# A change to a kernel

A Trainium2 kernel in raw Bass. Each change is traced through the code before it is run; then its result is given, and at the end why.

## The inputs

From the reference program:

~~~python
D_MODEL = 1024
BATCH = 1
SEQ = 1024
DEPTH = 1
DEC_BATCH = 8
DEC_SEQ = 16
PAST_LEN = 1024
CHUNK = 64
HEAD_DIM = 64
WINDOW = 128
WIN_CHUNKS = WINDOW // CHUNK
WIN_ROWS = WIN_CHUNKS * CHUNK
BAND = (WIN_CHUNKS + 1) * CHUNK
A_HEADS = 8
A_KV_HEADS = 2
A_GROUP = A_HEADS // A_KV_HEADS
A_WIDTH = A_HEADS * HEAD_DIM
A_KV_COLS = A_KV_HEADS * HEAD_DIM
B_HEADS = 4
B_V_DIM = 2 * HEAD_DIM
B_WIDTH = B_HEADS * B_V_DIM
B_QK_COLS = B_HEADS * 2 * HEAD_DIM
MIX_WIDTH = A_WIDTH + B_WIDTH
PLE_DIM = 256
Q_BLOCK = 128
NORM_EPS = 1e-6
SUBLN_EPS = 1e-5
NEG_INF = -1e30
IN_SIZES = (A_WIDTH, A_KV_COLS, A_KV_COLS, A_WIDTH, B_QK_COLS, B_QK_COLS, B_WIDTH, B_WIDTH)
IN_COLS = sum(IN_SIZES)
SPLIT_AT = tuple(int(c) for c in np.cumsum(IN_SIZES)[:-1])
kernel_name = 'hymba_swa_sink_diffattn_alibi_streaming_step'
_drawn_inputs = setup_inputs
def setup_inputs(seed: int = 0) -> dict:
    key = jax.random.key(seed)
    ks = jax.random.split(key, 24)
    f = jnp.float32
    n = lambda k, shape, s=1.0: (jax.random.normal(k, shape, f) * s).astype(f)
    return {
        'x_prompt': n(ks[0], (BATCH, SEQ, D_MODEL)),
        'x_sample': n(ks[1], (DEC_BATCH, DEC_SEQ, D_MODEL)),
        'cache_a_k': n(ks[2], (DEPTH, DEC_BATCH, WIN_ROWS, A_KV_HEADS, HEAD_DIM)),
        'cache_a_v': n(ks[3], (DEPTH, DEC_BATCH, WIN_ROWS, A_KV_HEADS, HEAD_DIM)),
        'cache_b_k': n(ks[4], (DEPTH, DEC_BATCH, PAST_LEN, B_HEADS, 2 * HEAD_DIM)),
        'cache_b_v': n(ks[5], (DEPTH, DEC_BATCH, PAST_LEN, B_HEADS, B_V_DIM)),
        'p_prompt': n(ks[6], (DEPTH, BATCH, SEQ, PLE_DIM)),
        'p_sample': n(ks[7], (DEPTH, DEC_BATCH, DEC_SEQ, PLE_DIM)),
        'pre_norm_g': 1.0 + n(ks[8], (DEPTH, D_MODEL), 0.05),
        'post_norm_g': 1.0 + n(ks[9], (DEPTH, D_MODEL), 0.05),
        'w_in': n(ks[10], (DEPTH, D_MODEL, IN_COLS), D_MODEL ** -0.5),
        'a_sinks': n(ks[11], (DEPTH, A_HEADS), 0.5),
        'b_lambda_q1': n(ks[12], (DEPTH, HEAD_DIM), 0.1),
        'b_lambda_k1': n(ks[13], (DEPTH, HEAD_DIM), 0.1),
        'b_lambda_q2': n(ks[14], (DEPTH, HEAD_DIM), 0.1),
        'b_lambda_k2': n(ks[15], (DEPTH, HEAD_DIM), 0.1),
        'b_subln_g': 1.0 + n(ks[16], (DEPTH, B_V_DIM), 0.05),
        'w_out': n(ks[17], (DEPTH, MIX_WIDTH, D_MODEL), MIX_WIDTH ** -0.5),
        'w_gate': n(ks[18], (DEPTH, D_MODEL, D_MODEL), D_MODEL ** -0.5),
        'w_ple': n(ks[19], (DEPTH, PLE_DIM, D_MODEL), PLE_DIM ** -0.5),
        'ple_norm_g': 1.0 + n(ks[20], (DEPTH, D_MODEL), 0.05),
    }
def setup_inputs(seed=0):
    import zlib
    import numpy as np
    out = dict(_drawn_inputs(seed))
    spreads = {}
    factors = {'a_sinks': 5.123, 'b_lambda_q2': 8.0, 'ple_norm_g': 3.191}
    for name, (base, spread) in spreads.items():
        noise = np.random.default_rng([zlib.crc32(name.encode()), seed]).standard_normal(out[name].shape)
        drawn = base * np.exp(spread * noise) if base else spread * noise
        out[name] = __import__('jax').numpy.asarray(drawn.astype(out[name].dtype))
    for name, factor in factors.items():
        out[name] = (out[name] * factor).astype(out[name].dtype)
    return out
~~~

## The kernel

This version passes the check below. Parts that the changes do not touch are left out, as marked.

~~~python
from contextlib import ExitStack
import numpy as np
import concourse.bass as bass
from concourse import mybir
F32 = mybir.dt.float32
F32R = mybir.dt.float32r
ALU = mybir.AluOpType
ACT = mybir.ActivationFunctionType
AX_X = mybir.AxisListType.X
P = 128
D = 1024
KT = D // P
SEQ = 1024
NT = SEQ // P
DEC = 8
DSEQ = 16
TOK = SEQ + DEC * DSEQ
TT = TOK // P
NCH = 3
RUN = TOK // NCH
PAST = 1024
CHUNK = 64
NCHUNK = SEQ // CHUNK
BAND = 3 * CHUNK
WIN = 2 * CHUNK
HD = 64
AG = 4
BH = 4
PLE = 256
PKT = PLE // P
ROWS = 5 * P
LAMBDA_INIT = 0.2
EPS = 1e-6
SUB_EPS = 1e-5
MASKED = -1e30
HIGHEST = 3e38
SCALE = HD ** -0.5
NZ = 8
# ... lines 39 to 41 left out
G_KV = NZ // 2
G_Q = G_KV + NKV
G_IN = NB_IN // 2
def wait(eng, sem, value):
    if not isinstance(value, int) or value > 0:
        eng.wait_ge(sem, value)
# ... lines 48 to 59 left out
    first = 0
    for last, steps in pieces:
# ... lines 62 to 71 left out
        first = last
    for extra in range(most):
        tick(end, extra)
def stages(eng, last, period, steps):
    pipeline(eng, [lag for lag, _ in steps], [(last, [step for _, step in steps])], period)
def encoder_step(nc, xT, pT, w_in, w_out, w_gate, w_ple, gains, lam_in, sinks, tables,
                 kb_cache, vb_cache, ka_cache, va_cache, yT, kT_out, vT_out, rolled_k, rolled_v):
    z_dram = nc.dram_tensor("z_scratch", [NZ, P, TOK], F32, kind="Internal").ap()
    vnew_dram = nc.dram_tensor("v_new_scratch", [DEC * DSEQ, ROWS], F32, kind="Internal").ap()
    with ExitStack() as whole:
        qo = whole.enter_context(nc.sbuf_tensor("qo", [P, 8, TOK], F32))
        consts = whole.enter_context(nc.sbuf_tensor("consts", [P, 2 * P], F32))
        ident = consts[:, 0:P]
        ones = consts[:, P:2 * P]
        gain = whole.enter_context(nc.sbuf_tensor("gain", [P, gains.shape[1]], F32))
        g_pre, g_post, g_ple, g_sub = gain[:, 0:8], gain[:, 8:16], gain[:, 16:24], gain[:, 24:25]
        w_slot = [whole.enter_context(nc.sbuf_tensor(name, [P, KT, P], dtype))
                  for name, dtype in (("w_raw", F32), ("w_hi", F32R), ("w_lo", F32R))]
        with ExitStack() as attention:
            kT = attention.enter_context(nc.sbuf_tensor("kT", [P, 5, TOK], F32))
            v_tok = attention.enter_context(nc.sbuf_tensor("v_tok", [P, TT, ROWS], F32))
# ... lines 93 to 103 stand in the diff
class Maker:
    def __init__(self, nc, ctx, phase):
        self.nc, self.ctx, self.phase = nc, ctx, phase
    def sb(self, name, shape, dtype=F32):
        return self.ctx.enter_context(self.nc.sbuf_tensor(f"{self.phase}_{name}", shape, dtype))
    def ps(self, name, shape):
        return self.ctx.enter_context(self.nc.psum_tensor(f"{self.phase}_{name}", shape, F32))
    def sem(self, name):
        return self.ctx.enter_context(self.nc.semaphore(f"{self.phase}_{name}"))
class Rsqrt:
    STEPS = 5
    def __init__(self, mk, name, rows, cols, width, eps, places=None):
        if places is None:
            places = [mk.sb(f"{name}_{what}", [rows, cols])[:] for what in ("mean", "root", "guess", "rstd")]
        self.v, self.s, self.y, self.out = places
        self.by_dve = mk.sem(name + "_dve")
        self.by_act = mk.sem(name + "_act")
        self.width, self.eps = width, eps
    def mean(self, dve, total):
        dve.tensor_scalar(self.v, total, 1.0 / self.width, self.eps, ALU.mult, ALU.add).then_inc(self.by_dve, 1)
    def scalar(self, act, before=0):
        act.wait_ge(self.by_dve, self.STEPS * before + 1)
        act.activation(self.s, self.v, ACT.Sqrt).then_inc(self.by_act, 1)
    def invert(self, dve, before=0):
# ... lines 128 to 139 left out
    def vector(self, dve, total, before=0):
# ... lines 141 to 147 left out
    own = [mk.sb(name, [P, KT, P], dtype) for name, dtype in (("w_raw1", F32), ("w_hi1", F32R), ("w_lo1", F32R))]
# ... lines 149 to 153 left out
def project(nc, xT, w_in, gains, tables, z_dram, vnew_dram, kT_out, vT_out,
            ka_cache, va_cache, rolled_k, rolled_v, qo, kT, v_tok, consts, gain, w_slot, diff_q):
    ident, ones, g_pre = consts[:, 0:P], consts[:, P:2 * P], gain[:, 0:8]
    with ExitStack() as ctx:
        mk = Maker(nc, ctx, "in")
# ... lines 159 to 164 left out
        half = rms
        diag = total
        norm = Rsqrt(mk, "norm", P, TT, D, EPS, [tmp[0][:, i * TT:(i + 1) * TT] for i in range(4)])
# ... lines 168 to 173 left out
        stored = [mk.sem(f"stored{s}") for s in range(2)]
# ... lines 175 to 248 left out
            def gate(g, r):
                act.wait_ge(evacuated, 2 * g + r + 1)
                wait(act, stored[r], 16 * g)
                act.activation(squares[r][:], tmp[r][:], ACT.Sigmoid).then_inc(sigmoid, 1)
# ... lines 253 to 330 left out
        def _(dve):
# ... lines 332 to 363 left out
            def out_kv(g, r):
# ... lines 365 to 369 left out
                else:
                    if isinstance(g, int) and g == G_KV:
                        dve.wait_ge(silu, NZ)
                    else:
                        dve.wait_ge(v_turned, 3 * (g - G_KV))
                        dve.wait_ge(stored[1], 16 * g)
                    to = tmp[1][:]
                dve.tensor_tensor(by_runs(to), acc_runs(r), by_runs(rms[:]), ALU.mult).then_inc(evacuated, 1)
            def out_q(g, r):
                dve.wait_ge(product, 2 * g + r + 1)
                dve.scalar_tensor_tensor(out=by_runs(qo[:, 2 * (g - G_Q) + r, :]), in0=acc_runs(r), scalar=-SCALE,
                                         in1=by_runs(rms[:]), op0=ALU.mult, op1=ALU.mult).then_inc(evacuated, 1)
# ... lines 382 to 388 stand in the diff
        self.bias_b, self.bias_a = mk.sb("bias_b", [P, PAST + DSEQ]), mk.sb("bias_a", [P, WIN + DSEQ])
        self.pick = mk.sb("pick", [P, P])
# ... lines 391 to 398 stand in the diff
        self.neg_lam, self.tables, self.sinks = neg_lam, tables, sinks
        self.caches = kb_cache, ka_cache, vb_cache, va_cache, vnew_dram
    def load_tables(self, sp):
        for dst, src in ((self.band, self.tables["band"]), (self.sink, self.sinks)):
            sp.dma_start(dst[:], src).then_inc(self.band_in, 16)
        for dst, name in ((self.bias_b, "sample_b"), (self.bias_a, "sample_a"), (self.pick, "pick"),
                          (self.is_map, "is_map")):
            sp.dma_start(dst[:], self.tables[name]).then_inc(self.sample_in, 16)
    def load_keys(self, sp, item, r):
        sp.dma_start(self.kb[r][:], self.caches[0][item]).then_inc(self.kb_in[r], 16)
        sp.dma_start(self.ka[r][:], self.caches[1][item]).then_inc(self.kb_in[r], 16)
# ... lines 410 to 416 stand in the diff
    out = mk.sb("neg_lambda", [P, 1])
    arrived, by_dve, by_act = mk.sem("lam_in"), mk.sem("lam_dve"), mk.sem("lam_act")
    def load(sp):
        sp.dma_start(vec[:], lam_in).then_inc(arrived, 16)
    def vector(dve):
        dve.wait_ge(arrived, 16)
        dve.tensor_tensor(vec[:, 0:4:2, :], vec[:, 0:4:2, :], vec[:, 1:4:2, :], ALU.mult).then_inc(by_dve, 1)
# ... lines 424 to 426 left out
        dve.tensor_scalar(exps[:, 0:1], exps[:, 0:1], LAMBDA_INIT, None, ALU.add).then_inc(by_dve, 1)
# ... lines 428 to 434 left out
class DiffQ:
    def __init__(self, nc, ctx, qo, lam_in, tables):
        mk = Maker(nc, ctx, "diff_q")
        self.strip, self.strip_in = mk.sb("strip", [P, SEQ]), mk.sem("strip_in")
        self.tables = tables
        self.neg_lam, self.load_lambda, self.lambda_vector, self.lambda_scalar = neg_lambda(mk, lam_in)
        self.slot = [[mk.sb(f"slot{p}{m}", [P, P]) for m in range(2)] for p in range(2)]
        self.zeroed, self.ready, self.qo = mk.sem("zeroed"), mk.sem("ready"), qo
    def load(self, sp):
        self.load_lambda(sp)
        sp.dma_start(self.strip[:], self.tables["strip"]).then_inc(self.strip_in, 16)
# ... lines 446 to 449 left out
    def place(self, pool, h, t):
        for m in range(2):
            rows = slice(m * HD, (m + 1) * HD)
            pool.tensor_copy(self.slot[t % 2][m][rows, :],
                             self.qo[rows, BH + h, t * P:(t + 1) * P]).then_inc(self.ready, 1)
class WindowQ:
    def __init__(self, nc, ctx, qo):
        mk = Maker(nc, ctx, "window_q")
        self.slot = [mk.sb(f"slot{p}", [P, AG, P]) for p in range(2)]
        self.zeroed, self.ready, self.qo = mk.sem("zeroed"), mk.sem("ready"), qo
# ... lines 460 to 462 left out
    def place(self, pool, item, r):
        for m in range(2):
            rows, cols = slice(m * HD, (m + 1) * HD), slice(m * CHUNK, (m + 1) * CHUNK)
            pool.tensor_copy(self.slot[r][rows, :, cols],
                             self.qo[rows, 0:AG, bass.ds(item * CHUNK, CHUNK)]).then_inc(self.ready, 1)
# ... lines 468 to 495 stand in the diff
        inv = [mk.sb(f"inv{p}", [P, 2]) for p in range(4)]
        coef = mk.sb("coef", [P, 1])
        waited = mk.sb("waited", [P, 4])
        neg_lam, strip = ahead.neg_lam, diff_q.strip
        score = [mk.ps(f"score{m}", [P, SEQ]) for m in range(2)]
        blocks = mk.ps("blocks", [P, 2, 512])
        mixed = [mk.ps(f"mixed{p}", [P, 512]) for p in range(2)]
        scored, biased = mk.sem("scored"), mk.sem("biased")
        exp_done, inv_done = mk.sem("exp_done"), mk.sem("inv_done")
        coef_done, weighted = mk.sem("coef_done"), mk.sem("weighted")
        block_ready, block_out = mk.sem("block_ready"), mk.sem("block_out")
        av_done, o_done, stripped = mk.sem("av_done"), mk.sem("o_done"), mk.sem("stripped")
# ... lines 508 to 516 left out
        def _(pool):
            def place(h, t):
                if isinstance(h, int) and h == 0 and t < 2:
                    return
                pool.wait_ge(scored, 2 * (8 * h + t) - 2)
                diff_q.place(pool, h, t)
# ... lines 523 to 528 stand in the diff
        @block.tensor
        def _(pe):
            def scores(h, t):
                for m in range(2):
                    pe.wait_ge(q_ready, 2 * (8 * h + t) + m + 1)
                    wait(pe, biased, 2 * (8 * h + t) + m - 1)
# ... lines 535 to 538 left out
                    last.then_inc(scored, 1)
            def turn(h, t):
# ... lines 541 to 550 left out
            def average(h, t):
                pe.wait_ge(block_out, PER_HEAD * h + banks_before[t + 1])
                wait(pe, o_done, 8 * h + t - 1)
                for k in range(t + 1):
                    last = pe.matmul(mixed[t % 2][:, 0:P], turned[t % 2][:, k, :], v_tok[:, k, bass.ds((h + 1) * P, P)],
                                     start=(k == 0), stop=(k == t))
                last.then_inc(av_done, 1)
# ... lines 558 to 591 left out
            def take(h, t):
                dve.wait_ge(av_done, 8 * h + t + 1)
                dve.tensor_scalar(o[:, 8 * h + t, :], mixed[t % 2][:, 0:P], inv[t % 4][:, 0:1], None,
                                  ALU.mult).then_inc(o_done, 1)
# ... lines 596 to 617 left out
def window_prompt(nc, ahead, window_q, sample_q, diff_o, qo, kT, v_tok, ident, g_sub):
    NORM = NCHUNK // 4
    with ExitStack() as ctx:
        mk = Maker(nc, ctx, "win")
# ... lines 622 to 624 left out
        prob = [mk.sb(f"prob{p}", [P, AG, 2 * P]) for p in range(2)]
        turned = [mk.sb(f"turned{p}", [P, 2, AG * P]) for p in range(2)]
        o = [mk.sb(f"o{p}", [P, AG, P]) for p in range(2)]
        top = [mk.sb(f"top{p}", [P, AG]) for p in range(2)]
        nmax = [mk.sb(f"nmax{p}", [P, AG]) for p in range(2)]
        over = [mk.sb(f"over{p}", [P, AG]) for p in range(2)]
        sink_e = [mk.sb(f"sink_e{p}", [P, AG]) for p in range(2)]
        norm = [mk.sb(f"norm{p}", [P, AG]) for p in range(2)]
        den = [mk.sb(f"den{p}", [P, AG]) for p in range(2)]
        inv = [mk.sb(f"inv{p}", [P, AG]) for p in range(2)]
# ... lines 635 to 640 left out
        score = mk.ps("score", [P, 2, 512])
        blocks = mk.ps("blocks", [P, 2, 512])
        mixed = mk.ps("mixed", [P, 512])
        o_turn = mk.ps("o_turn", [P, 512])
        d_turn = mk.ps("d_turn", [P, 512])
        padded, nsink_done, scored = mk.sem("padded"), mk.sem("nsink_done"), mk.sem("scored")
        biased, max_ready, over_done = mk.sem("biased"), mk.sem("max_ready"), mk.sem("over_done")
        exp_done, den_done, inv_done = mk.sem("exp_done"), mk.sem("den_done"), mk.sem("inv_done")
        block_ready, out_act, out_dve = mk.sem("block_ready"), mk.sem("out_act"), mk.sem("out_dve")
        av_done, o_done, o_turned, o_out = mk.sem("av_done"), mk.sem("o_done"), mk.sem("o_turned"), mk.sem("o_out")
        d_squared, d_summed, d_scaled = mk.sem("d_squared"), mk.sem("d_summed"), mk.sem("d_scaled")
        d_turned, d_out, gain_done = mk.sem("d_turned"), mk.sem("d_out"), mk.sem("gain_done")
        def seen(g, r):
            if isinstance(g, int) and g == 0:
                return P, CHUNK * (r + 1)
            return CHUNK * r, BAND
# ... lines 657 to 664 stand in the diff
                pool.memset(prob[p][:, :, (1 - p) * BAND:(1 - p) * BAND + CHUNK], 0.0).then_inc(padded, 1)
            pool.wait_ge(padded, 2)
            def place(g, r):
                if isinstance(g, int) and g == 0:
                    return
                pool.wait_ge(scored, 2 * g + r - 1)
                window_q.place(pool, 2 * g + r, r)
            stages(pool, NCHUNK // 2, 2, [(0, place)])
            pool.wait_ge(window_q.ready, 2 * NCHUNK)
            sample_q.zero(pool)
            pool.wait_ge(sample_q.zeroed, 4)
# ... lines 676 to 753 left out
            def clear(g, r):
                item = 2 * g + r
                dve.wait_ge(block_ready, item + 1)
                dve.tensor_copy(turned[r][:, 1, :], blocks[:, 1, :]).then_inc(out_dve, 1)
            def take(g, r):
                item = 2 * g + r
                dve.wait_ge(av_done, item + 1)
                wait(dve, o_turned, item - 1)
                dve.tensor_tensor(o[r][:], mixed[:].rearrange("p (h c) -> p h c", h=AG),
                                  inv[r][:, :, None].to_broadcast([P, AG, P]), ALU.mult).then_inc(o_done, 1)
# ... lines 764 to 782 left out
        def _(act):
            def exponent(g, r):
                item = 2 * g + r
                col, n = seen(g, r)
                act.wait_ge(over_done, item + 1)
                for h in range(AG):
                    act.activation(prob[r][:, h, col:col + n], prob[r][:, h, col:col + n], ACT.Exp, scale=-1.0,
                                   bias=nmax[r][:, h:h + 1], accum_out=norm[r][:, h:h + 1]).then_inc(exp_done, 1)
                act.activation(sink_e[r][:], over[r][:], ACT.Exp).then_inc(exp_done, 1)
            def clear(g, r):
                item = 2 * g + r
                act.wait_ge(block_ready, item + 1)
                if isinstance(g, int) and g == 0:
                    act.nop().then_inc(out_act, 1)
                else:
                    act.activation(turned[r][:, 0, :], blocks[:, 0, :], ACT.Copy).then_inc(out_act, 1)
# ... lines 799 to 810 left out
            def store_diff(g, r):
# ... lines 812 to 815 left out
                act.activation(qo[:, BH + g - NORM, 512 * r:512 * r + 512], d_turn[:], ACT.Copy,
                               scale=gain_sub[:]).then_inc(d_out, 1)
            def root_diff(g, r):
                if isinstance(g, int) and g == NORM and r == 0:
                    sub.scalar(act)
            pipeline(act, (1, 0, 3, 0, 1, 2), [
                (NORM, (clear, exponent, store_o, square_diff, None, None)),
                (2 * NORM, (clear, exponent, store_o, None, root_diff, store_diff))], 2)
            act.wait_ge(o_out, 2 * NCHUNK)
# ... lines 825 to 948 stand in the diff
            dve.tensor_scalar(nsink[:], ahead.sink[:, AG:AG + 1], -1.0, None, ALU.mult).then_inc(rows_done, 1)
# ... lines 950 to 1030 stand in the diff
    with ExitStack() as ctx:
        mk = Maker(nc, ctx, "mrg")
        a_hi, a_lo = mk.sb("a_hi", [P, KT, TOK], F32R), mk.sb("a_lo", [P, KT, TOK], F32R)
        mix = mk.sb("mix", [P, KT, TOK])
        x = qo
# ... lines 1036 to 1052 left out
        gain_done, gated, a_hi_done, a_lo_done = mk.sem("gain_done"), mk.sem("gated"), mk.sem("a_hi_done"), mk.sem("a_lo_done")
# ... lines 1054 to 1276 left out
        def _(dve):
# ... lines 1278 to 1339 left out
            for j in range(NB):
# ... lines 1341 to 1343 left out
                for n in range(1 if j < NB - 1 else NCH):
# ... lines 1345 to 1347 left out
                    dve.tensor_tensor(y, y, gate, ALU.mult).then_inc(ple_gated, 1)
                    dve.wait_ge(ple_gated, j + 1 + n)
                    dve.tensor_tensor(y, y, part(x[:, j, :]), ALU.add).then_inc(y_done, 1)
def _slopes(n):
    return 2.0 ** (-8.0 * np.arange(1, n + 1) / n)
def _tables():
    row = np.arange(P)
    eye = np.eye(P)
    dist = np.abs(row[:, None] + SEQ - P - np.arange(SEQ)[None, :])
    strip = _slopes(BH)[0] * dist
    strip[:CHUNK, SEQ - CHUNK:] = -MASKED * 64
    rel = np.abs((row % CHUNK)[:, None] + WIN - np.arange(BAND)[None, :])
    slope_a = _slopes(2 * AG).reshape(2, AG)
# ... lines 1361 to 1367 stand in the diff
                sample_b=sample_b, sample_a=sample_a, pick=pick, is_map=np.stack([1 - second, second], 1))
    return {k: np.ascontiguousarray(v, dtype=np.float32) for k, v in made.items()}
def _blocks(w, columns):
    picked = w[:, columns]
    k = w.shape[0] // P
# ... lines 1373 to 1375 left out
def kernel(**inputs):
# ... lines 1377 to 1391 left out
    sinks = np.concatenate([np.repeat(sink.reshape(2, AG), CHUNK, 0), np.repeat(sink, DSEQ)[:, None]], 1)
# ... lines 1393 to 1399 left out
        kb_cache=f["cache_b_k"][0].transpose(0, 3, 2, 1),
        vb_cache=f["cache_b_v"][0].reshape(DEC, PAST // P, P, BH * P).transpose(0, 2, 1, 3),
        ka_cache=f["cache_a_k"][0].reshape(DEC, WIN, P).transpose(0, 2, 1),
        va_cache=f["cache_a_v"][0].reshape(DEC, WIN, P),
    )
    arrays = {k: np.ascontiguousarray(v) for k, v in arrays.items()}
    tables = _tables()
    nc = _bacc.Bacc("TRN2", target_bir_lowering=False, num_devices=1)
    def dram(name, shape, kind):
        return nc.dram_tensor(name, list(shape), F32, kind=kind).ap()
# ... lines 1410 to 1414 left out
    encoder_step(nc, tables=table_args, **args)
# ... lines 1416 to 1425 left out
    return tuple(np.ascontiguousarray(a) for a in (
        y[:SEQ].reshape(1, SEQ, D), y[SEQ:].reshape(DEC, DSEQ, D),
        new_a[0][0], new_a[1][0], new_b[0][0], new_b[1][0], rolled[0], rolled[1], new_b[0][1], new_b[1][1]))
~~~

## The check

Each version is built for the chip and then run in the instruction-level simulator with its race detector on. The run must end, and the outputs must be finite and agree with the reference within bounds. A version can fail by a data race, a semaphore race, a deadlock, NaN or inf, wrong values, a read of memory that it has not written, or a refusal by the build. The simulator fills memory that was never written with NaN and refuses most reads of bytes that still belong to an earlier tile.

## Change 1, to the kernel above

~~~diff
--- before.py
+++ after.py
@@ -93,11 +93,12 @@
             diff_q = DiffQ(nc, attention, qo, lam_in, tables)
             project(nc, xT, w_in, gains, tables, z_dram, vnew_dram, kT_out, vT_out,
                     ka_cache, va_cache, rolled_k, rolled_v, qo, kT, v_tok, consts, gain, w_slot, diff_q)
-            ahead = Ahead(nc, attention, kT, v_tok, diff_q.neg_lam, sinks, tables, kb_cache, vb_cache, ka_cache, va_cache, vnew_dram)
+            arena = attention.enter_context(nc.sbuf_tensor("arena", [P, 2 * BH * PAST], F32))
+            ahead = Ahead(nc, attention, kT, v_tok, arena, diff_q.neg_lam, sinks, tables, kb_cache, vb_cache, ka_cache, va_cache, vnew_dram)
             window_q, sample_q = WindowQ(nc, attention, qo), SampleQ(nc, attention, qo)
             with ExitStack() as prompt:
                 diff_o = prompt.enter_context(nc.sbuf_tensor("diff_o", [P, BH * NT, P], F32))
-                diff_prompt(nc, ahead, diff_q, window_q, diff_o, qo, kT, v_tok, ident)
+                diff_prompt(nc, ahead, diff_q, window_q, diff_o, arena, qo, kT, v_tok, ident)
                 window_prompt(nc, ahead, window_q, sample_q, diff_o, qo, kT, v_tok, ident, g_sub)
             sample(nc, ahead, sample_q, w_out, w_slot, z_dram, qo, kT, ident)
         merge(nc, w_slot, xT, pT, w_out, w_gate, w_ple, z_dram, yT, qo, ident, ones, g_sub, g_post, g_ple)
@@ -382,7 +383,7 @@
             pipeline(dve, (0,), [(G_KV, (out_z,)), (G_Q, (out_kv,)), (G_IN, (out_q,))], 2)
             dve.wait_ge(evacuated, NB_IN)
 class Ahead:
-    def __init__(self, nc, ctx, kT, v_tok, neg_lam, sinks, tables, kb_cache, vb_cache, ka_cache, va_cache, vnew_dram):
+    def __init__(self, nc, ctx, kT, v_tok, arena, neg_lam, sinks, tables, kb_cache, vb_cache, ka_cache, va_cache, vnew_dram):
         mk = Maker(nc, ctx, "ahead")
         self.band = mk.sb("band", [P, AG, BAND])
         self.sink = mk.sb("sink", [P, AG + 1])
@@ -391,8 +392,11 @@
         self.is_map = mk.sb("is_map", [P, 2])
         self.ka = [mk.sb(f"ka{p}", [P, WIN]) for p in range(2)]
         self.va = [mk.sb(f"va{p}", [P, P]) for p in range(2)]
-        self.vn = [mk.sb(f"vn{p}", [DSEQ, ROWS]) for p in range(2)]
-        self.kb, self.vb = [kT[:, 1:1 + BH, 0:PAST]], [v_tok[:, 0:PAST // P, P:ROWS]]
+        self.own = [mk.sb(f"own{p}", [P, ROWS]) for p in range(2)]
+        half = BH * PAST
+        self.kb = [kT[:, 1:1 + BH, 0:PAST], arena[:, 0:half].rearrange("p (h k) -> p h k", h=BH)]
+        self.vb = [v_tok[:, 0:PAST // P, P:ROWS], arena[:, half:2 * half].rearrange("p (k c) -> p k c", k=PAST // P)]
+        self.own_zeroed = mk.sem("own_zeroed")
         self.band_in, self.sample_in = mk.sem("band_in"), mk.sem("sample_in")
         self.kb_in = [mk.sem(f"kb_in{p}") for p in range(2)]
         self.vb_in = [mk.sem(f"vb_in{p}") for p in range(2)]
@@ -410,7 +414,12 @@
     def load_values(self, sp, item, r):
         sp.dma_start(self.vb[r][:], self.caches[2][item]).then_inc(self.vb_in[r], 16)
         sp.dma_start(self.va[r][:], self.caches[3][item]).then_inc(self.vb_in[r], 16)
-        sp.dma_start(self.vn[r][:], self.caches[4][bass.ds(item * DSEQ, DSEQ), :]).then_inc(self.vb_in[r], 16)
+        new = self.caches[4][item * DSEQ:(item + 1) * DSEQ]
+        sp.dma_start(self.own[r][0:DSEQ, P:ROWS], new[:, P:ROWS]).then_inc(self.vb_in[r], 16)
+        sp.dma_start(self.own[r][P - DSEQ:P, 0:P], new[:, 0:P]).then_inc(self.vb_in[r], 16)
+    def zero_own(self, pool):
+        for p in range(2):
+            pool.memset(self.own[p][:], 0.0).then_inc(self.own_zeroed, 1)
 def neg_lambda(mk, lam_in):
     vec = mk.sb("lam_vec", [P, 4, HD])
     dots, exps = mk.sb("lam_dots", [P, 2]), mk.sb("lam_exps", [P, 2])
@@ -468,28 +477,27 @@
 class SampleQ:
     def __init__(self, nc, ctx, qo):
         mk = Maker(nc, ctx, "sample_q")
-        self.slot_b = [mk.sb(f"slot_b{p}", [P, BH * P]) for p in range(2)]
+        self.slot_b = [mk.sb(f"slot_b{p}", [P, P]) for p in range(2)]
         self.slot_a = [mk.sb(f"slot_a{p}", [P, P]) for p in range(2)]
         self.zeroed, self.ready, self.qo = mk.sem("zeroed"), mk.sem("ready"), qo
     def zero(self, pool):
         for p in range(2):
             pool.memset(self.slot_b[p][:], 0.0).then_inc(self.zeroed, 1)
             pool.memset(self.slot_a[p][:], 0.0).then_inc(self.zeroed, 1)
+    PLACES = 4
     def place(self, pool, item, r):
-        tokens = bass.ds(SEQ + item * DSEQ, DSEQ)
+        tokens = slice(SEQ + item * DSEQ, SEQ + (item + 1) * DSEQ)
         for m in range(2):
             rows = slice(m * HD, (m + 1) * HD)
-            to = self.slot_b[r][rows, :].rearrange("p (h x) -> p h x", x=P)
-            for h in range(BH):
-                first = (2 * h + m) * DSEQ
-                pool.tensor_copy(to[:, h, first:first + DSEQ], self.qo[rows, BH + h, tokens]).then_inc(self.ready, 1)
+            pool.tensor_copy(self.slot_b[r][rows, :].rearrange("p (h m t) -> p h m t", h=BH, m=2)[:, :, m],
+                             self.qo[rows, BH:2 * BH, tokens]).then_inc(self.ready, 1)
             pool.tensor_copy(self.slot_a[r][rows, m * HD:(m + 1) * HD].rearrange("p (g t) -> p g t", g=AG),
                              self.qo[rows, 0:AG, tokens]).then_inc(self.ready, 1)
-def diff_prompt(nc, ahead, diff_q, window_q, o, qo, kT, v_tok, ident):
+def diff_prompt(nc, ahead, diff_q, window_q, o, arena, qo, kT, v_tok, ident):
     with ExitStack() as ctx:
         mk = Maker(nc, ctx, "diff")
         slot, q_ready = diff_q.slot, diff_q.ready
-        prob = [mk.sb(f"prob{p}", [P, 2, SEQ]) for p in range(4)]
+        prob = [arena[:, 2 * SEQ * p:2 * SEQ * (p + 1)].rearrange("p (m k) -> p m k", m=2) for p in range(4)]
         turned = [mk.sb(f"turned{p}", [P, NT, P]) for p in range(2)]
         nmax = [mk.sb(f"nmax{p}", [P, 2]) for p in range(2)]
         norm = [mk.sb(f"norm{p}", [P, 2]) for p in range(2)]
@@ -523,6 +531,7 @@
             stages(pool, BH, NT, [(0, place)])
             pool.wait_ge(q_ready, 2 * BH * NT)
             window_q.zero(pool)
+            ahead.zero_own(pool)
             pool.wait_ge(window_q.zeroed, 2)
             for item in range(2):
                 window_q.place(pool, item, item)
@@ -657,8 +666,10 @@
         block = ctx.enter_context(nc.Block())
         @block.sync
         def _(sp):
-            ahead.load_keys(sp, 0, 0)
-            ahead.load_values(sp, 0, 0)
+            sp.wait_ge(ahead.own_zeroed, 2)
+            for item in range(2):
+                ahead.load_keys(sp, item, item)
+                ahead.load_values(sp, item, item)
         @block.gpsimd
         def _(pool):
             for p in range(2):
@@ -825,124 +836,136 @@
             act.wait_ge(d_out, 2 * NORM)
 def sample(nc, ahead, sample_q, w_out, w_slot, z_dram, qo, kT, ident):
     ROW = 2 * DSEQ
+    NB_KEYS = PAST // P
+    OWN, CACHE_A = NB_KEYS, NB_KEYS + 1
+    FIRST_A = PAST + P - DSEQ
+    PLACES = sample_q.PLACES
     with ExitStack() as ctx:
         mk = Maker(nc, ctx, "smp")
-        ahead.kb.append(mk.sb("kb1", [P, BH, PAST]))
-        ahead.vb.append(mk.sb("vb1", [P, PAST // P, BH * P]))
-        kb, vb, ka, va, vn = ahead.kb, ahead.vb, ahead.ka, ahead.va, ahead.vn
+        kb, vb, ka, va, own = ahead.kb, ahead.vb, ahead.ka, ahead.va, ahead.own
         nsink = mk.sb("nsink", [P, 1])
         row_coef = mk.sb("row_coef", [P, 1])
         slot_b, slot_a, q_ready = sample_q.slot_b, sample_q.slot_a, sample_q.ready
         z = mk.sb("z", [P, SEQ])
-        prob_b, prob_a = mk.sb("prob_b", [P, PAST + DSEQ]), mk.sb("prob_a", [P, WIN + DSEQ])
-        turned = mk.sb("turned", [P, 11, P])
+        prob = [mk.sb(f"prob{p}", [P, PAST + 2 * P]) for p in range(2)]
+        turned = [mk.sb(f"turned{p}", [P, NB_KEYS + 2, P]) for p in range(2)]
         waited = mk.sb("waited", [P, 1])
-        by_b, by_a = mk.sb("by_b", [P, P]), mk.sb("by_a", [P, P])
-        o_b = mk.sb("o_b", [P, P])
-        top, nmax, inv = mk.sb("top", [P, 1]), mk.sb("nmax", [P, 2]), mk.sb("inv", [P, 2])
-        over, coef, den = mk.sb("over", [P, 1]), mk.sb("coef", [P, 1]), mk.sb("den", [P, 2])
+        o_b, o_a = mk.sb("o_b", [P, P]), mk.sb("o_a", [P, P])
+        top, nmax, over = mk.sb("top", [P, 1]), mk.sb("nmax", [P, 2]), mk.sb("over", [P, 1])
         norm = mk.sb("norm", [P, 3])
+        den = mk.sb("den", [P, 2])
+        inv = [mk.sb(f"inv{p}", [P, 2]) for p in range(2)]
+        coef = [mk.sb(f"coef{p}", [P, 1]) for p in range(2)]
         score = mk.ps("score", [P, 3, 512])
         blocks = mk.ps("blocks", [P, 3, 512])
-        mixed_b = mk.ps("mixed_b", [P, 512])
-        mixed_a = mk.ps("mixed_a", [P, 512])
+        mixed = mk.ps("mixed", [P, 512])
+        post = mk.ps("post", [P, 512])
         score_b = score[:].rearrange("p b c -> p (b c)")[:, 0:PAST + DSEQ]
         score_a = score[:, 2, P:P + WIN + DSEQ]
+        mixed_b, mixed_a = mixed[:, 0:P], mixed[:, P:2 * P]
+        post_b, post_a = post[:, 0:P], post[:, P:2 * P]
         z_in, w_in, w_hi_done, w_lo_done = mk.sem("z_in"), mk.sem("w_in"), mk.sem("w_hi_done"), mk.sem("w_lo_done")
         rows_done, scored, z_sample_in = mk.sem("rows_done"), mk.sem("scored"), mk.sem("z_sample_in")
-        biased, max_ready, over_done = mk.sem("biased"), mk.sem("max_ready"), mk.sem("over_done")
+        padded, biased, max_ready, over_done = mk.sem("padded"), mk.sem("biased"), mk.sem("max_ready"), mk.sem("over_done")
         exp_done, den_done, inv_done = mk.sem("exp_done"), mk.sem("den_done"), mk.sem("inv_done")
-        coef_done, turner_ready, block_ready = mk.sem("coef_done"), mk.sem("turner_ready"), mk.sem("block_ready")
+        coef_done, block_ready = mk.sem("coef_done"), mk.sem("block_ready")
         out_act, out_dve = mk.sem("out_act"), mk.sem("out_dve")
         av_done, o_done, posted = mk.sem("av_done"), mk.sem("o_done"), mk.sem("posted")
-        stored_a, stored_b, gated = mk.sem("stored_a"), mk.sem("stored_b"), mk.sem("gated")
+        stored, gated = mk.sem("stored"), mk.sem("gated")
         block = ctx.enter_context(nc.Block())
         @block.sync
         def _(sp):
+            def load_z(i):
+                wait(sp, gated, i)
+                sp.dma_start(z[:], z_dram[i][:, 0:SEQ]).then_inc(z_in, 16)
             sp.dma_start(w_slot[0][:], w_out[0]).then_inc(w_in, 16)
-            def load(g, r):
-                item = 2 * g + r
-                if not isinstance(g, int) or item > 0:
-                    wait(sp, scored, item - 1)
-                    ahead.load_keys(sp, item, r)
-                    wait(sp, av_done, item - 1)
-                    ahead.load_values(sp, item, r)
-                wait(sp, gated, item)
-                sp.dma_start(z[:], z_dram[item][:, 0:SEQ]).then_inc(z_in, 16)
-            stages(sp, DEC // 2, 2, [(0, load)])
+            load_z(0)
+            for i in range(2, DEC):
+                sp.wait_ge(scored, i - 1)
+                ahead.load_keys(sp, i, i % 2)
+                sp.wait_ge(av_done, i - 1)
+                ahead.load_values(sp, i, i % 2)
+                load_z(i - 1)
+            load_z(DEC - 1)
             sp.wait_ge(w_lo_done, 1)
             sp.dma_start(w_slot[0][:],
                          z_dram[:, :, SEQ:TOK].rearrange("b p t -> p b t")).then_inc(z_sample_in, 16)
             sp.wait_ge(z_sample_in, 16)
         @block.gpsimd
         def _(pool):
-            def place(g, r):
-                item = 2 * g + r
-                if isinstance(g, int) and g == 0:
-                    return
-                pool.wait_ge(scored, item - 1)
-                pool.wait_ge(gated, item - 1)
-                sample_q.place(pool, item, r)
-            def gate(g, r):
-                item = 2 * g + r
-                pool.wait_ge(z_in, 16 * (item + 1))
-                last = isinstance(g, int) and item == DEC - 1
-                pool.wait_ge(q_ready, 10 * (item + 1 if last else item + 2))
-                pool.tensor_tensor(qo[:, item, 0:SEQ], qo[:, item, 0:SEQ], z[:], ALU.mult).then_inc(gated, 1)
-            stages(pool, DEC // 2, 2, [(0, place), (1, gate)])
-            pool.wait_ge(gated, DEC)
+            for p in range(2):
+                pool.memset(prob[p][:, PAST + DSEQ:FIRST_A], 0.0).then_inc(padded, 1)
+            def gate(i):
+                pool.wait_ge(z_in, 16 * (i + 1))
+                pool.tensor_tensor(qo[:, i, 0:SEQ], qo[:, i, 0:SEQ], z[:], ALU.mult).then_inc(gated, 1)
+            for i in range(2, DEC):
+                pool.wait_ge(scored, i - 1)
+                sample_q.place(pool, i, i % 2)
+                gate(i - 2)
+            for i in range(DEC - 2, DEC):
+                gate(i)
             pool.wait_ge(w_hi_done, 1)
             pool.tensor_tensor(w_slot[2][:], w_slot[0][:], w_slot[1][:].bitcast(F32),
                                ALU.subtract).then_inc(w_lo_done, 1)
+            pool.wait_ge(gated, DEC)
             pool.wait_ge(w_lo_done, 1)
         @block.tensor
         def _(pe):
-            def scores(g, r):
-                item = 2 * g + r
-                pe.wait_ge(ahead.kb_in[r], 32 * (g + 1))
-                pe.wait_ge(q_ready, 10 * (item + 1))
-                wait(pe, biased, 2 * item)
+            def scores(i):
+                r = i % 2
+                own_tokens = slice(SEQ + i * DSEQ, SEQ + (i + 1) * DSEQ)
+                pe.wait_ge(ahead.kb_in[r], 32 * (i // 2 + 1))
+                pe.wait_ge(q_ready, PLACES * (i + 1))
+                wait(pe, biased, 2 * i)
                 for c in range(3):
                     n = 512 if c < 2 else DSEQ
                     for h in range(BH):
-                        keys = (kb[r][:, h, c * 512:(c + 1) * 512] if c < 2 else
-                                kT[:, h + 1, bass.ds(SEQ + item * DSEQ, DSEQ)])
-                        pe.matmul(score[:, c, 0:n], slot_b[r][:, h * P:(h + 1) * P], keys,
-                                  start=(h == 0), stop=(h == BH - 1))
-                pe.matmul(score_a[:, 0:WIN], slot_a[r][:], ka[r][:], start=True, stop=True)
-                pe.matmul(score_a[:, WIN:WIN + DSEQ], slot_a[r][:], kT[:, 0, bass.ds(SEQ + item * DSEQ, DSEQ)],
+                        rows = slice(h * ROW, (h + 1) * ROW)
+                        keys = kb[r][:, h, c * 512:(c + 1) * 512] if c < 2 else kT[:, h + 1, own_tokens]
+                        pe.matmul(score[rows, c, 0:n], slot_b[r][:, rows], keys, start=True, stop=True)
+                pe.matmul(score_a[:, 0:DSEQ], slot_a[r][:], kT[:, 0, own_tokens], start=True, stop=True)
+                pe.matmul(score_a[:, DSEQ:DSEQ + WIN], slot_a[r][:], ka[r][:],
                           start=True, stop=True).then_inc(scored, 1)
-            def turn(g, r):
-                item = 2 * g + r
-                pe.wait_ge(turner_ready, 2 * (item + 1))
-                pe.matmul(blocks[:, 2, 0:P], prob_a[:, 0:P], by_a[:], start=True, stop=True)
-                pe.matmul(blocks[0:DSEQ, 2, P:2 * P], prob_b[:, PAST:PAST + DSEQ], by_b[:], start=True, stop=True)
-                pe.matmul(blocks[0:DSEQ, 2, 2 * P:3 * P], prob_a[:, WIN:WIN + DSEQ], by_a[:],
-                          start=True, stop=True).then_inc(block_ready, 1)
-                for j in range(2):
-                    for i in range(4):
-                        last = pe.matmul(blocks[:, j, i * P:(i + 1) * P],
-                                         prob_b[:, (4 * j + i) * P:(4 * j + i + 1) * P], by_b[:], start=True, stop=True)
+            def turn(i):
+                pe.wait_ge(exp_done, 3 * (i + 1))
+                if i < 2:
+                    pe.wait_ge(padded, i + 1)
+                wait(pe, out_act, 2 * i)
+                wait(pe, out_dve, i)
+                for j in range(3):
+                    for k in range(4 * j, min(4 * j + 4, NB_KEYS + 2)):
+                        last = pe.transpose(blocks[:, j, (k % 4) * P:(k % 4 + 1) * P],
+                                            prob[i % 2][:, k * P:(k + 1) * P], ident)
                     last.then_inc(block_ready, 1)
-            def post(g, r):
-                item = 2 * g + r
-                pe.wait_ge(o_done, BH * (item + 1))
-                pe.wait_ge(stored_a, 2 * (item + 1))
-                pe.transpose(mixed_a[:, P:2 * P], o_b[:], ident).then_inc(posted, 1)
-            def average(g, r):
-                item = 2 * g + r
-                pe.wait_ge(ahead.vb_in[r], 48 * (g + 1))
-                pe.wait_ge(out_act, 2 * (item + 1))
-                pe.wait_ge(out_dve, 2 * (item + 1))
-                wait(pe, o_done, BH * item)
-                wait(pe, stored_b, item)
-                for k in range(PAST // P):
-                    pe.matmul(mixed_b[:], turned[:, k, :], vb[r][:, k, :], start=(k == 0), stop=False)
-                pe.matmul(mixed_b[:], turned[0:DSEQ, 9, :], vn[r][:, P:ROWS], start=False, stop=True)
-                pe.matmul(mixed_a[:, 0:P], va[r][:], turned[:, 8, :], start=True, stop=False)
-                pe.matmul(mixed_a[:, 0:P], vn[r][:, 0:P], turned[0:DSEQ, 10, :],
-                          start=False, stop=True).then_inc(av_done, 1)
-            stages(pe, DEC // 2, 2, [(1, turn), (2, post), (0, scores), (1, average)])
+            def average(i):
+                r = i % 2
+                pe.wait_ge(ahead.vb_in[r], 64 * (i // 2 + 1))
+                pe.wait_ge(out_act, 2 * (i + 1))
+                pe.wait_ge(out_dve, i + 1)
+                wait(pe, o_done, 2 * i)
+                for k in range(NB_KEYS + 1):
+                    for h in range(BH):
+                        rows = slice(h * ROW, (h + 1) * ROW)
+                        values = vb[r][:, k, h * P:(h + 1) * P] if k < OWN else own[r][:, (h + 1) * P:(h + 2) * P]
+                        pe.matmul(mixed_b[rows], turned[r][:, k, rows], values, start=(k == 0), stop=(k == OWN))
+                pe.matmul(mixed_a, turned[r][:, CACHE_A, :], va[r][:], start=True, stop=False)
+                pe.matmul(mixed_a, turned[r][:, OWN, :], own[r][:, 0:P], start=False, stop=True).then_inc(av_done, 1)
+            def put(i):
+                pe.wait_ge(o_done, 2 * (i + 1))
+                wait(pe, stored, 3 * i)
+                pe.matmul(post_b, o_b[:], ahead.pick[:], start=True, stop=True)
+                pe.transpose(post_a, o_a[:], ident).then_inc(posted, 1)
+            for i in range(DEC):
+                scores(i)
+                if i >= 2:
+                    put(i - 2)
+                if i >= 1:
+                    turn(i - 1)
+                    average(i - 1)
+            turn(DEC - 1)
+            put(DEC - 2)
+            average(DEC - 1)
+            put(DEC - 1)
         @block.vector
         def _(dve):
             dve.wait_ge(ahead.sample_in, 64)
@@ -950,81 +973,86 @@
             dve.scalar_tensor_tensor(out=row_coef[:], in0=ahead.is_map[:, 1:2], scalar=ahead.neg_lam[:, 0:1],
                                      in1=ahead.is_map[:, 0:1], op0=ALU.mult, op1=ALU.add).then_inc(rows_done, 1)
             dve.wait_ge(rows_done, 2)
-            def bias(g, r):
-                item = 2 * g + r
-                dve.wait_ge(scored, item + 1)
-                wait(dve, block_ready, 3 * item)
+            def bias(i):
+                dve.wait_ge(scored, i + 1)
+                wait(dve, exp_done, 3 * i)
+                wait(dve, block_ready, 3 * (i - 1))
                 dve.memset(waited[:], 0.0)
-                dve.tensor_tensor_reduce(prob_b[:], score_b, ahead.bias_b[:], 1.0, HIGHEST, ALU.add, ALU.min,
-                                         nmax[:, 0:1]).then_inc(biased, 1)
-                dve.tensor_tensor_reduce(prob_a[:], score_a, ahead.bias_a[:], 1.0, HIGHEST, ALU.add, ALU.min,
-                                         top[:]).then_inc(biased, 1)
-                dve.wait_ge(biased, 2 * (item + 1))
+                dve.tensor_tensor_reduce(prob[i % 2][:, 0:PAST + DSEQ], score_b, ahead.bias_b[:], 1.0, HIGHEST,
+                                         ALU.add, ALU.min, nmax[:, 0:1]).then_inc(biased, 1)
+                dve.tensor_tensor_reduce(prob[i % 2][:, FIRST_A:PAST + 2 * P], score_a, ahead.bias_a[:], 1.0, HIGHEST,
+                                         ALU.add, ALU.min, top[:]).then_inc(biased, 1)
+                dve.wait_ge(biased, 2 * (i + 1))
                 dve.tensor_tensor(nmax[:, 1:2], top[:], nsink[:], ALU.min).then_inc(max_ready, 1)
-                dve.wait_ge(max_ready, item + 1)
+                dve.wait_ge(max_ready, i + 1)
                 dve.tensor_tensor(over[:], nmax[:, 1:2], nsink[:], ALU.subtract).then_inc(over_done, 1)
-            def factors(g, r):
-                item = 2 * g + r
-                dve.wait_ge(exp_done, 3 * (item + 1))
+            def factors(i):
+                dve.wait_ge(exp_done, 3 * (i + 1))
                 dve.tensor_copy(den[:, 0:1], norm[:, 0:1]).then_inc(den_done, 1)
                 dve.tensor_tensor(den[:, 1:2], norm[:, 1:2], norm[:, 2:3], ALU.add).then_inc(den_done, 1)
-                dve.wait_ge(den_done, 2 * (item + 1))
-                dve.reciprocal(inv[:], den[:]).then_inc(inv_done, 1)
-                dve.wait_ge(inv_done, item + 1)
-                dve.tensor_scalar(by_a[:], ident, inv[:, 1:2], None, ALU.mult).then_inc(turner_ready, 1)
-                dve.tensor_tensor(coef[:], inv[:, 0:1], row_coef[:], ALU.mult).then_inc(coef_done, 1)
-                dve.wait_ge(coef_done, item + 1)
-                dve.tensor_scalar(by_b[:], ahead.pick[:], coef[:, 0:1], None, ALU.mult).then_inc(turner_ready, 1)
-            def clear(g, r):
-                item = 2 * g + r
-                dve.wait_ge(block_ready, 3 * item + 1)
-                wait(dve, av_done, item)
-                dve.tensor_copy(turned[:, 8, :], blocks[:, 2, 0:P]).then_inc(out_dve, 1)
-                dve.tensor_copy(turned[0:DSEQ, 9:11, :],
-                                blocks[0:DSEQ, 2, P:3 * P].rearrange("p (k c) -> p k c", k=2)).then_inc(out_dve, 1)
-            def take(g, r):
-                item = 2 * g + r
-                dve.wait_ge(av_done, item + 1)
-                wait(dve, posted, item)
-                for h in range(BH):
-                    rows = slice(h * ROW, (h + 1) * ROW)
-                    dve.tensor_copy(o_b[rows, :], mixed_b[rows, h * P:(h + 1) * P]).then_inc(o_done, 1)
-            stages(dve, DEC // 2, 2, [(1, factors), (2, take), (1, clear), (0, bias)])
+                dve.wait_ge(den_done, 2 * (i + 1))
+                dve.reciprocal(inv[i % 2][:], den[:]).then_inc(inv_done, 1)
+                dve.wait_ge(inv_done, i + 1)
+                dve.tensor_tensor(coef[i % 2][:], inv[i % 2][:, 0:1], row_coef[:], ALU.mult).then_inc(coef_done, 1)
+            def clear(i):
+                dve.wait_ge(block_ready, 3 * (i + 1))
+                wait(dve, av_done, i - 1)
+                dve.tensor_copy(turned[i % 2][:, 8:10, :],
+                                blocks[:, 2, 0:2 * P].rearrange("p (k c) -> p k c", k=2)).then_inc(out_dve, 1)
+            def take(i):
+                dve.wait_ge(av_done, i + 1)
+                wait(dve, posted, i)
+                dve.wait_ge(coef_done, i + 1)
+                dve.tensor_scalar(o_b[:], mixed_b, coef[i % 2][:, 0:1], None, ALU.mult).then_inc(o_done, 1)
+                dve.tensor_scalar(o_a[:], mixed_a, inv[i % 2][:, 1:2], None, ALU.mult).then_inc(o_done, 1)
+            for i in range(DEC):
+                if i >= 2:
+                    take(i - 2)
+                bias(i)
+                if i >= 1:
+                    clear(i - 1)
+                factors(i)
+            take(DEC - 2)
+            clear(DEC - 1)
+            take(DEC - 1)
         @block.scalar
         def _(act):
             act.wait_ge(w_in, 16)
             act.activation(w_slot[1][:], w_slot[0][:], ACT.Copy).then_inc(w_hi_done, 1)
-            def exponent(g, r):
-                item = 2 * g + r
-                act.wait_ge(over_done, item + 1)
-                act.activation(prob_b[:], prob_b[:], ACT.Exp, scale=-1.0, bias=nmax[:, 0:1],
-                               accum_out=norm[:, 0:1]).then_inc(exp_done, 1)
-                act.activation(prob_a[:], prob_a[:], ACT.Exp, scale=-1.0, bias=nmax[:, 1:2],
-                               accum_out=norm[:, 1:2]).then_inc(exp_done, 1)
+            def exponent(i):
+                act.wait_ge(over_done, i + 1)
+                wait(act, den_done, 2 * i)
+                act.activation(prob[i % 2][:, 0:PAST + DSEQ], prob[i % 2][:, 0:PAST + DSEQ], ACT.Exp, scale=-1.0,
+                               bias=nmax[:, 0:1], accum_out=norm[:, 0:1]).then_inc(exp_done, 1)
+                act.activation(prob[i % 2][:, FIRST_A:PAST + 2 * P], prob[i % 2][:, FIRST_A:PAST + 2 * P], ACT.Exp,
+                               scale=-1.0, bias=nmax[:, 1:2], accum_out=norm[:, 1:2]).then_inc(exp_done, 1)
                 act.activation(norm[:, 2:3], over[:], ACT.Exp).then_inc(exp_done, 1)
-            def clear(g, r):
-                item = 2 * g + r
+            def clear(i):
+                wait(act, av_done, i - 1)
                 for j in range(2):
-                    act.wait_ge(block_ready, 3 * item + j + 2)
-                    act.activation(turned[:, 4 * j:4 * j + 4, :], blocks[:, j, :].rearrange("p (k c) -> p k c", k=4),
-                                   ACT.Copy).then_inc(out_act, 1)
-            def store_a(g, r):
-                item = 2 * g + r
-                act.wait_ge(av_done, item + 1)
+                    act.wait_ge(block_ready, 3 * i + j + 1)
+                    act.activation(turned[i % 2][:, 4 * j:4 * j + 4, :],
+                                   blocks[:, j, :].rearrange("p (k c) -> p k c", k=4), ACT.Copy).then_inc(out_act, 1)
+            def store(i):
+                tokens = slice(SEQ + i * DSEQ, SEQ + (i + 1) * DSEQ)
+                act.wait_ge(posted, i + 1)
                 for m in range(2):
                     rows = slice(m * HD, (m + 1) * HD)
-                    act.activation(qo[rows, 0:AG, bass.ds(SEQ + item * DSEQ, DSEQ)],
-                                   mixed_a[rows, m * HD:(m + 1) * HD].rearrange("p (g t) -> p g t", g=AG),
-                                   ACT.Copy).then_inc(stored_a, 1)
-            def store_b(g, r):
-                item = 2 * g + r
-                act.wait_ge(posted, item + 1)
-                act.activation(qo[:, BH:8, bass.ds(SEQ + item * DSEQ, DSEQ)],
-                               mixed_a[:, P:2 * P].rearrange("p (h x) -> p h x", x=ROW)[:, :, 0:DSEQ],
-                               ACT.Copy).then_inc(stored_b, 1)
-            stages(act, DEC // 2, 2, [(2, store_a), (1, clear), (2, store_b), (0, exponent)])
-            act.wait_ge(stored_a, 2 * DEC)
-            act.wait_ge(stored_b, DEC)
+                    act.activation(qo[rows, 0:AG, tokens],
+                                   post_a[rows, m * HD:(m + 1) * HD].rearrange("p (g t) -> p g t", g=AG),
+                                   ACT.Copy).then_inc(stored, 1)
+                act.activation(qo[:, BH:8, tokens],
+                               post_b.rearrange("p (h x) -> p h x", x=ROW)[:, :, 0:DSEQ], ACT.Copy).then_inc(stored, 1)
+            for i in range(DEC):
+                exponent(i)
+                if i >= 2:
+                    store(i - 2)
+                if i >= 1:
+                    clear(i - 1)
+            clear(DEC - 1)
+            for i in range(DEC - 2, DEC):
+                store(i)
+            act.wait_ge(stored, 3 * DEC)
 def merge(nc, w_slot, xT, pT, w_out, w_gate, w_ple, z_dram, yT, qo, ident, ones, g_sub, g_post, g_ple):
     NB = 8
     PLE0, GATE0, END = NB, 2 * NB, 3 * NB
@@ -1361,7 +1389,8 @@
     band = np.stack([slope_a[row // CHUNK, g][:, None] * rel for g in range(AG)], 1)
     query = row % DSEQ
     sample_b = _slopes(BH)[row // (2 * DSEQ)][:, None] * np.abs(query[:, None] + PAST - np.arange(PAST + DSEQ)[None, :])
-    sample_a = slope_a.reshape(-1)[row // DSEQ][:, None] * np.abs(query[:, None] + WIN - np.arange(WIN + DSEQ)[None, :])
+    keys_a = np.concatenate([WIN + np.arange(DSEQ), np.arange(WIN)])
+    sample_a = slope_a.reshape(-1)[row // DSEQ][:, None] * np.abs(query[:, None] + WIN - keys_a[None, :])
     pick = (row[None, :] == (row // (2 * DSEQ) * 2 * DSEQ + query)[:, None])
     second = (row // DSEQ) % 2
     made = dict(consts=np.concatenate([eye, np.ones((P, P))], 1), strip=strip, band=band,
~~~

### Trace

1. Hunks in order.
- `encoder_step`: new SBUF `arena` [128, 8192] fp32.
- `Ahead`: `own[p]` [128, 640] replaces `vn`; `kb[1]`, `vb[1]` move into `arena`; new semaphore `own_zeroed`.
- `load_values`: four DMAs; new `zero_own`.
- `SampleQ`: `slot_b` [128, 128]; `place` makes 4 increments of `ready`.
- `diff_prompt`: `prob` becomes views of `arena`; Pool calls `zero_own`.
- `window_prompt`: sync loads items 0 and 1 after `own_zeroed`.
- `sample`: loops unrolled; `prob`, `turned`, `inv`, `coef` doubled; PSUM `score` (3 banks), `blocks` (3), `mixed`, `post`; new `padded`, `stored`.
- `_tables`: `sample_a` puts own keys first.

2. Space. `arena` is 32 KiB, the size of the four removed `prob` tiles, and it replaces `kb1` and `vb1` in `sample`. It now also lives through `window_prompt`; that total cannot be formed, since lines 622 to 624 and 635 to 640 are left out. PSUM in `sample` is 3+3+1+1 = 8 banks.

3. `arena` and `own`. `prob` of `diff_prompt` and the item 1 loads lie in different blocks. The passing code already overwrites `kT[:, 1:1 + BH, 0:PAST]` across that same boundary. `sp.wait_ge(ahead.own_zeroed, 2)` orders the memsets before the DMAs. `kb_in[r]` gains 32 per item, matching `32 * (i // 2 + 1)`; `vb_in[r]` gains 64, matching `64 * (i // 2 + 1)`. Reload of item i waits `scored >= i - 1` and `av_done >= i - 1`, which are the readers of item i-2. PE has consumed the earlier count by then, so no threshold is ambiguous.

4. Layout of `prob`, width 1280. FIRST_A = 1136. Columns 0:1040 are map B, 1040:1136 the zero pad, 1136:1152 own A keys, 1152:1280 cached A keys. Block 8 is columns 1024:1152. After the transpose, partitions 0:16 are B own keys and 112:128 are A own keys. `own` holds B values in rows 0:16, columns 128:640, and A values in rows 112:128, columns 0:128, with zeros elsewhere, so cross terms vanish. `score_a` and `keys_a` both put own keys first. `pe.wait_ge(padded, i + 1)` covers the pad. Every column read has a writer.

5. PSUM bits. `scores` uses `start=True, stop=True` throughout, so nothing accumulates. In `average`, k=0 starts four groups, h on partitions 32h:32h+32. The Trainium skill, "PSUM — Partial Sum Buffer", states that a start clears bits only on the quadrants written, so these groups are independent. The `mixed_a` group starts after k=8 has closed them. Output partitions 0, 32, 64, 96 are column tile positions. The sums hold.

6. `q_ready`. Items 0 and 1 are placed in lines left out; at 4 each they give 8. `PLACES * (i + 1)` is 4, 8, 12, up to 32. Could a later item's increments meet an earlier wait? `place(2)` waits `scored >= 1`, not 2. It can run before PE waits for 8, but that follows a block boundary at which the count was already 8. `place(3)` waits `scored >= 2` and follows `place(2)` on Pool. PE's wait for 12 may come while `place(3)` increments, from the same queue; the old code had this shape with 10. The slot rewrite is closed by `scored >= i - 1`.

7. Removed Pool waits. `gate` lost `q_ready`, and `place` lost `gated`. `gate(i)` touches `qo[:, i, 0:SEQ]`; `place` reads columns from SEQ up. These bytes are disjoint. `store(i)` writes the tokens that `place(i)` read, ordered through `q_ready`, `scored`, `posted`. `z`: `load_z(i)` waits `gated >= i`, and `gate(i)` waits `16 * (i + 1)`.

8. Progress. PE order: s0, s1, t0, a0, s2, p0, t1, a1, s3. DVE: b0, f0, b1, c0, f1, take0, b2, c1. ACT: e0, e1, c0, e2, st0, c1.
- s1 needs `biased >= 2` (b0). t0 needs e0. b1 needs s1, e0. e1 needs b1, f0.
- a0 needs ACT c0 (after e1) and DVE c0. s2 needs keys 2 (`scored >= 1`), `place(2)`, b1.
- p0 needs take0, which needs a0 and f0. t1 needs e1, c0.
- a1 needs ACT c1, behind e2 and st0. e2 needs b2, which needs s2 and `block_ready >= 3`. st0 needs p0. DVE c1 needs t1.
- s3 needs keys 3. Sync first passes `av_done >= 1` and `load_z(1)` (gate0, after `place(2)`). `place(3)` follows gate0.
- i=7: keys 7 follow `load_z(5)`, needing gate4, after `place(6)`, needing s4. All are earlier.
- Tail: PE t7, p6, a7, p7; DVE f7, take6, c7, take7; ACT e7, st5, c6, c7, st6, st7. t7 needs ACT c6, behind st5, which needs p5, issued before t6. p6 needs `stored >= 18`. a7 needs c7; p7 needs `stored >= 21`, st6 after p6. No cycle appears.

9. Cross-engine hazards.
- `score`: s(i) waits `biased >= 2i`.
- `prob[i % 2]`: b(i) waits `block_ready >= 3(i-1)`, which is t(i-2) complete.
- `nmax`, `over`: b(i) waits `exp_done >= 3i`.
- `norm`: e(i) waits `den_done >= 2i`.
- `blocks`: t(i) waits `out_act >= 2i`, `out_dve >= i`. ACT reads banks 0, 1 and DVE bank 2, each after its own `block_ready` count.
- `turned[r]`: both clears wait `av_done >= i - 1`.
- `mixed`: a(i) waits `o_done >= 2i`; only DVE reads it.
- `post`: p(i) waits `stored >= 3i`; only ACT reads it.
- `o_b`, `o_a`: take(i) waits `posted >= i`.
- `pick`: loaded under `sample_in`, seen by DVE before `o_done`.
Each access has its closing wait.

10. Same-engine neighbours on DVE. Is a rewrite ordered after the earlier read?
- `den`: f(i) writes; the reciprocal of f(i-1) was waited by `inv_done >= i`.
- `top`: read before `max_ready`, which DVE waits.
- `inv[i % 2]`, `coef[i % 2]`: take(i-2) reads them, and f(i) rewrites in the same trip. DVE never waits on `o_done`. Is there a chain? take(i-2), b(i), c(i-1), f(i). c(i-1) waits t(i-1); on PE, p(i-2) precedes t(i-1) and waits `o_done >= 2(i-1)`, which is take(i-2) complete. For i=2: p0 waits 2, then t1 raises `block_ready` to 6, c1 waits 6, f2 follows. For i=7: p5, t6, c6, f7. The chain closes it.
- `inv` read in take(i): `coef_done >= i + 1` follows `inv_done`.
- `waited`: consecutive memsets carry no increment, with waited DVE increments between them.

11. Weights. Pool's subtract waits `w_hi_done`, which follows `w_in`; sync overwrites `w_slot[0]` after `w_lo_done`. `pool.wait_ge(gated, DEC)` remains at the end.

12. Values. `slot_b` column is 32h+16m+t, nonzero on rows of map m, matching `sample_b` and `is_map`. `o_b` is [query row, value], scaled by `coef`. `post_b = o_b.T @ pick` sums both maps into column 32h+t, read as `[:, :, 0:DSEQ]`. `o_a` is [query row, both kv heads], transposed to `post_a`; rows m and columns m select the right head. The transpose clears bits in the `post` bank only after `post_b` is complete.

13. Forecast. No certain fault follows from the printed lines. The riskiest new access is the rewrite of `inv` and `coef` in `factors`, closed through `pe.wait_ge(o_done, 2 * (i + 1))` in `put` and `dve.wait_ge(block_ready, 3 * (i + 1))`. Remaining risks are a refusal of the 32-partition matmul outputs or of SBUF space in `window_prompt`, and an unprinted count in lines 676 onward. A pass is expected.

Verdict before the run: it passes the check (chance of passing: 66 in 100).

### Result

The version failed with a data race.

~~~text
RaceCondition: Serialization hazard (Pool instruction with Q7 core 4 writing SBUF partitions 64-79 then Pool instruction with Q7 core 0 writing SBUF partitions 64-79): the earlier instruction is Pool instruction #116 and engine Pool is only synchronized with Pool instructions through #114 when the current instruction issues; two Q7 cores both reading, or both writing, the same 16 SBUF partitions at the same time can corrupt data and hang the Pool engine (seen on trn2 hardware). Make the Pool engine wait for the earlier instruction's completion before it issues the current one.
Earlier instruction:
I-2316 :  PL Memset out=[dt.float32@ahead_own1_set:[[640, 128], [1, 640]]] mode=Const constant=0  update:S[ahead_own_zeroed]++1
Current instruction:
I-2319 :  PL TensorCopy out=[dt.float32@window_q_slot0_set+32832:[[512, 64], [128, 4], [1, 64]]] in=[dt.float32@qo_set+589824:[[9216, 64], [1152, 4], [1, 64]]]  update:S[window_q_ready]++1
~~~

## Trying a fix

The message pairs memset #116 of `own[1]`, all 128 partitions, so core 4 writes 64-79, with `window_q.place` for item 0, m=1, whose operand starts at partition 64, so core 0 writes 64-79. Pool is synchronized through #114 only: `pool.wait_ge(window_q.zeroed, 2)` covers the earlier memsets, while the added `ahead.zero_own(pool)` has no Pool wait; only sync waits `own_zeroed`. Pool must wait for 2 there; the copies follow at once, so no later place serves. `sample` repeats the slip: the `padded` memsets precede `place(2)`, and step 7 judged bytes alone when `place` lost `gated` and `gate` lost `q_ready`. Full-height gates and half-height copies alternate, so each needs the other's completion: `padded` 2, `q_ready` PLACES * (i + 1), and `gated` i - 2.

~~~diff
--- before.py
+++ after.py
@@ -533,4 +533,5 @@
             window_q.zero(pool)
             ahead.zero_own(pool)
+            pool.wait_ge(ahead.own_zeroed, 2)
             pool.wait_ge(window_q.zeroed, 2)
             for item in range(2):
@@ -896,4 +897,5 @@
             for p in range(2):
                 pool.memset(prob[p][:, PAST + DSEQ:FIRST_A], 0.0).then_inc(padded, 1)
+            pool.wait_ge(padded, 2)
             def gate(i):
                 pool.wait_ge(z_in, 16 * (i + 1))
@@ -901,5 +903,7 @@
             for i in range(2, DEC):
                 pool.wait_ge(scored, i - 1)
+                wait(pool, gated, i - 2)
                 sample_q.place(pool, i, i % 2)
+                pool.wait_ge(q_ready, PLACES * (i + 1))
                 gate(i - 2)
             for i in range(DEC - 2, DEC):
~~~

Each switch between full-height and half-height Pool work now has a completion wait. Every added count comes from Pool instructions already issued: two memsets, i - 2 gates before `place(i)`, and 4 * (i + 1) copies after it, so no cycle arises. The last rests on items 0 and 1 likely giving 8. No space is added. A fault hidden behind the first, in the rewritten `sample` or the 32-partition matmuls, remains the main risk; a pass is favoured. Chance of passing: 77 in 100.

The patched version passed the check.

The pass confirms the order at the reported pair, though the patched version was not run on a chip. The patch cures the fault. No run tested the three waits in `sample` alone; `q_ready` rests on a guess that left-out lines place items 0 and 1. "Each switch" is too wide: from `window_q.place` to the `prob` memsets of `window_prompt`, only a block boundary is printed.

## Why change 1 failed

Two Q7 cores must not both write, or both read, the same 16 partitions at once, even in different tensors: the message states this rule. The Trainium skill, "GPSIMD Engine Reference", adds that consecutive Pool instructions are no barrier between cores. Before the change, `pool.wait_ge(window_q.zeroed, 2)` counted the last Pool instructions issued ahead of the copies. The message reports corruption and hangs on trn2.

The trace in hindsight. Step 3 checked `zero_own` only against its DMA consumers: "`sp.wait_ge(ahead.own_zeroed, 2)` orders the memsets before the DMAs." No step visited its Pool neighbours; step 10 covered DVE alone.

Step 7 dismissed the removed `q_ready` and `gated` waits with "These bytes are disjoint." The removed `pool.wait_ge(gated, item - 1)` ordered Pool behind itself on disjoint bytes, as does `pool.wait_ge(padded, 2)` in `window_prompt`, which signalled a rule beyond byte overlap. The patched version puts such waits back.

Step 6 says that "the old code had this shape with 10". There, `place(3)` waited `gated >= 2`, and `gate` of item 1 had waited `q_ready >= 30`, so the count that PE waits for was reached before `place(3)` issued. The patched version restores that with 12.

Step 11 says that `pool.wait_ge(gated, DEC)` "remains at the end", but the change moved it from before the subtract to after it. The patched version leaves it there and passes: both the gates and the subtract cover all 128 partitions, and their bytes are disjoint.

The counts of steps 2, 4, 8 and 10 recount correctly. Step 13's feared refusals did not occur: the build accepted the 32-partition matmul outputs and `arena`.

To carry over. When a Pool instruction is added or a Pool self-wait is removed, look for pairs of Pool compute instructions in which different Q7 cores both read, or both write, the same 16 partitions, as when the start partitions differ and the ranges overlap. The earlier must be known complete before the later issues, for example by a wait on its semaphore or on a count that can only be reached after it completes, or by an explicit drain. Disjoint bytes do not close such a pair.
